# A change to a kernel

A Trainium2 kernel in Tile. Each change is traced through the code before it is run; then its result is given, and at the end why.

## The inputs

From the reference program:

~~~python
D_MODEL = 1024
BATCH = 1
SEQ = 512
DEPTH = 1
D_RNN = 1344
RNN_BLOCKS = 16
RNN_BLOCK_W = D_RNN // RNN_BLOCKS
RNN_CONV_W = 4
LRU_C = 8.0
N_HEADS = 16
N_KV = 4
HEAD_DIM = 64
GROUP = N_HEADS // N_KV
CMP_LEN = 32
CMP_STRIDE = 16
CMP_HIDDEN = 128
SEL_LEN = 64
N_SELECT = 16
WINDOW = 512
Q_BLOCK = 64
D_FF = 3 * D_MODEL
FFN_CONV_W = 3
EPS = 1e-6
NEG = -1e30
FORCE = 1e6
kernel_name = 'hybrid_rglru_nsa_convffn'
_drawn_inputs = setup_inputs
def setup_inputs(seed: int = 0) -> dict:
    key = jax.random.key(seed)
    k = jax.random.split(key, 28)
    def nrm(kk, shape, scale):
        return jax.random.normal(kk, shape, jnp.float32) * scale
    d, hd = D_MODEL, HEAD_DIM
    n_in = 2 * D_RNN + N_HEADS * hd + 6 * N_KV * hd + 3 * N_HEADS + 2 * d
    u = jax.random.uniform(k[9], (D_RNN,), jnp.float32, 0.9, 0.999)
    sg = u ** (1.0 / LRU_C)
    lam = jnp.log(sg) - jnp.log1p(-sg)
    return {
        'x': nrm(k[0], (BATCH, SEQ, d), 1.0),
        'norm1_g': 1.0 + nrm(k[1], (d,), 0.02),
        'w_in': nrm(k[2], (d, n_in), d ** -0.5),
        'rnn_conv_w': nrm(k[3], (RNN_CONV_W, D_RNN), RNN_CONV_W ** -0.5),
        'rnn_conv_b': nrm(k[4], (D_RNN,), 0.02),
        'rg_w_a': nrm(k[5], (RNN_BLOCKS, RNN_BLOCK_W, RNN_BLOCK_W), RNN_BLOCK_W ** -0.5),
        'rg_b_a': nrm(k[6], (D_RNN,), 0.02),
        'rg_w_x': nrm(k[7], (RNN_BLOCKS, RNN_BLOCK_W, RNN_BLOCK_W), RNN_BLOCK_W ** -0.5),
        'rg_b_x': nrm(k[8], (D_RNN,), 0.02),
        'lru_lambda': lam,
        'w_rnn_out': nrm(k[10], (D_RNN, d), D_RNN ** -0.5),
        'q_norm_g': 1.0 + nrm(k[11], (hd,), 0.02),
        'k_cmp_norm_g': 1.0 + nrm(k[12], (hd,), 0.02),
        'k_slc_norm_g': 1.0 + nrm(k[13], (hd,), 0.02),
        'k_win_norm_g': 1.0 + nrm(k[14], (hd,), 0.02),
        'cmp_pe_k': nrm(k[15], (CMP_LEN, hd), 0.1),
        'cmp_w1_k': nrm(k[16], (CMP_LEN * hd, CMP_HIDDEN), (CMP_LEN * hd) ** -0.5),
        'cmp_w2_k': nrm(k[17], (CMP_HIDDEN, hd), CMP_HIDDEN ** -0.5),
        'cmp_pe_v': nrm(k[18], (CMP_LEN, hd), 0.1),
        'cmp_w1_v': nrm(k[19], (CMP_LEN * hd, CMP_HIDDEN), (CMP_LEN * hd) ** -0.5),
        'cmp_w2_v': nrm(k[20], (CMP_HIDDEN, hd), CMP_HIDDEN ** -0.5),
        'w_attn_out': nrm(k[21], (N_HEADS * hd, d), (N_HEADS * hd) ** -0.5),
        'w_out': nrm(k[22], (d, d), d ** -0.5),
        'norm2_g': 1.0 + nrm(k[23], (d,), 0.02),
        'w_up': nrm(k[24], (d, 2 * D_FF), d ** -0.5),
        'ffn_conv_w': nrm(k[25], (FFN_CONV_W, 2 * D_FF), FFN_CONV_W ** -0.5),
        'ffn_conv_b': nrm(k[26], (2 * D_FF,), 0.02),
        'w_down': nrm(k[27], (D_FF, d), D_FF ** -0.5),
    }
def setup_inputs(seed=0):
    import zlib
    import numpy as np
    out = dict(_drawn_inputs(seed))
    spreads = {}
    factors = {'norm1_g': 6.662,
     'rg_b_a': 24.75,
     'rg_b_x': 8.0,
     'q_norm_g': 8.0,
     'k_cmp_norm_g': 50.155,
     'k_slc_norm_g': 8.0,
     'k_win_norm_g': 8.0,
     'cmp_pe_k': 8.0,
     'cmp_pe_v': 27.536,
     'norm2_g': 15.532,
     'ffn_conv_b': 15.375,
     'rnn_conv_b': 3.635}
    for name, (base, spread) in spreads.items():
        noise = np.random.default_rng([zlib.crc32(name.encode()), seed]).standard_normal(out[name].shape)
        drawn = base * np.exp(spread * noise) if base else spread * noise
        out[name] = jnp.asarray(drawn.astype(out[name].dtype))
    for name, factor in factors.items():
        out[name] = (out[name] * factor).astype(out[name].dtype)
    return out
~~~

## The kernel

This version passes the check below. Parts that the changes do not touch are left out, as marked.

~~~python
from contextlib import ExitStack, nullcontext
import numpy as np
import concourse.bass as bass
import concourse.tile as tile
from concourse import mybir
F32 = mybir.dt.float32
F32R = mybir.dt.float32r
I32 = mybir.dt.int32
AF = mybir.ActivationFunctionType
ALU = mybir.AluOpType
AX = mybir.AxisListType
PSUM = bass.MemoryType.PSUM
S = 512
D = 1024
D_RNN = 1344
D_FF = 3072
CH = 126
NCH = 11
NEG = -8e30
EPS = 1e-6
KO = D // 128
FC = D_FF // 128
P_G1, P_G2, P_KS, P_KW, P_KC, P_QG = 0, 8, 16, 17, 18, 19
P_CW, P_CB, P_BA, P_BX, P_LAM = 20, 64, 75, 86, 97
P_FW, P_FB = 108, 252
NP_ = 300
C_ID, C_ONE, C_MASK, C_CM, C_C01, C_BO, C_RM, C_HL = 0, 128, 256, 768, 896, 1024, 1026, 1030
NC_ = 1032
FILLS = [("q", 2), ("q", 3), ("qn", 1), ("k", 1), ("mga", 0), ("mga", 1), ("q", 4), ("q", 5), ("kf", 2), ("qn", 2),
         ("v", 1), ("mga", 2), ("q", 6), ("mga", 3), ("q", 7), ("qn", 3)]
FILLS += [("mga", 4), ("kf", 3)] + [("mga", c) for c in range(5, 8)] + [("mgr", c) for c in range(8)]
FILL_RATE = 1.8
PRO = 5
FILL_MORE = {(0, 0): 2, (0, 1): 1.5, (1, 5): 0.8, (4, 0): 0.8, (4, 1): 1.5, (4, 2): 1.2, (4, 3): 0.5, (7, 3): 1, (8, 0): 2, (12, 1): 2, (15, 1): 1}
FILL_CP = 1.2
LAG = 2
STEPS = (1, 1, 2, 2, 0, 0)
CMP_AT, CSTEP = 3, 4
MS_L0, MS_L, KL1, KL2, QN_L = 4, 3, 12, 14, 6
MS1, RT1, SQ_W = 3, 8, 4
VP0 = 4
HPRI = 200
DVE_LO = (("q", 0), ("w1v", 0))
NPL = 6
DLAST = 2
SUM_AT, SUM_RATE = 20, ((43, 1.0), (66, 2.4), (82, 16.0), (116, 2.0), (999, 3.0))
WLEAD = 2
EARLY = "mmSSSmmSSmmm"
RNN_STEPS = ("rx0 rx1 rx2 rx3 rg0 rx4 rx5 rg1 scan0 rgate0 rgate1 rg2 rgate2 rgate3 rx6 gelu0 rx7 rgate4 rgate5 rg3 "
             "scan1 rx8 rx9 rgate6 rx10 rgate7 gelu1 rgate8 rg4 rg5 scan2 rgate9 gelu2")
RNN_STEPS = [(s.rstrip("0123456789"), int(s.lstrip("abcdefghijklmnopqrstuvwxyz"))) for s in RNN_STEPS.split()]
MERGE = ("roa0 roa1 roa2 rob0 a0 a1 roa3 b0 b1 roa4 rob1 a2 b2 roa5 a3 b3 roa6 rob2 a4 b4 a5 b5 roa7 rob3 "
# ... lines 53 to 77 left out
PLAN = weight_plan()
WIDX = {(n, c): i for i, (n, c, _) in enumerate(PLAN)}
def drain(g):
    while True:
        try:
            next(g)
        except StopIteration as e:
            return e.value
def rows(c):
    return min(CH, D_RNN - CH * c)
class Kern:
    def __init__(self, tc, nc, a, out):
        self.tc, self.nc, self.a, self.out = tc, nc, a, out
        self.wpos = 0
        self.wpri = 0
        self.pool_lo = False
        self.wready = {}
        self.sum_steps = self.sums()
        self.sum_at = SUM_AT
        self.sum_done = NPL - 1
        self.rp2 = None
    def wtiles(self, rp=None, one=True):
        one = one and rp is not None
        raw = (rp or self.wp).tile([128, 1024], F32, name="wraw", bufs=1 if one else 2)
        hi = self.wp.tile([128, 1024], F32R, name="whi", bufs=3)
        lo = self.wp.tile([128, 1024], F32R, name="wlo", bufs=3)
        return raw, hi, lo
    def _wprep(self, i, rp=None, pri=None):
        nc = self.nc
        name, c, n = PLAN[i]
        more = self.rp2 if rp is None and i % 2 else None
        if name == "w2":
            raw = self.ea.tile([128, n], F32, name="w2r")
            hi, lo = (self.wp.tile([128, 1024], F32R, name=t, bufs=3) for t in ("whi", "wlo"))
        else:
            raw, hi, lo = self.wtiles(rp or more, more is None)
        w = self.a["w"][i, :, :n]
        if name in ("u1", "u2", "u3"):
            while self.sum_done < c:
                next(self.sum_steps)
            s = lambda n: self.ws[c][32 * n:32 * n + 32].rearrange("r (p x) -> (r p) x", p=4)
            q = {"u1": ((0, 512, w[:, 0:512]), (512, 1024, s(3))),
                 "u2": ((0, 512, s(0)), (512, 1024, s(1))),
                 "u3": ((0, 512, s(2)), (512, 1024, w[:, 512:1024]))}[name]
        else:
            q = ((0, n, w),)
        for o, e, src in q:
            dma = nc.sync.dma_start(raw[:, o:e], src)
        while self.sum_at <= i:
            with self.tc.issue_after(dma.ins):
                next(self.sum_steps, None)
            self.sum_at += next(r for n, r in SUM_RATE if self.sum_at < n)
        with self.tc.high_priority(self.wpri if pri is None else pri):
            self.last_hi = nc.scalar.copy(hi[:, :n], raw[:, :n])
            if self.pool_lo and (name, c) not in DVE_LO:
                for o in range(0, n, 256):
                    e = slice(o, min(o + 256, n))
                    nc.gpsimd.tensor_sub(lo[:, e], raw[:, e], hi[:, e].bitcast(F32))
            else:
                e = 512 if name == "rob" else n
                nc.vector.tensor_sub(lo[:, :e], raw[:, :e], hi[:, :e].bitcast(F32))
        if name == "rob":
            r = rows(NCH - 1)
            b = lambda x: x[:r, 512:].rearrange("p (m b c) -> p m b c", m=2, b=2)[:, :, 1]
            with self.tc.high_priority(HPRI):
                nc.vector.tensor_sub(b(hi), b(raw), b(hi).bitcast(F32))
        if name == "rg" and n == 1024:
            x = hi[:, 512:]
            with self.tc.high_priority(HPRI):
                nc.scalar.activation(x, x.bitcast(F32), AF.Copy, scale=self.cc[:, C_HL:C_HL + 1])
                nc.vector.scalar_tensor_tensor(x, lo[:, 512:].bitcast(F32), self.cc[:, C_HL + 1:C_HL + 2],
                                               x.bitcast(F32), ALU.mult, ALU.add)
        self.wready[(name, c)] = (hi, lo)
    def w(self, name, c, ahead=1):
        i = WIDX[(name, c)]
        while self.wpos <= min(i + ahead, len(PLAN) - 1):
            self._wprep(self.wpos)
            self.wpos += 1
        return self.wready.pop((name, c))
    def mm3(self, ps, wt, cols, rhs, first, last, rows=128):
        nc = self.nc
        wh, wl = (w[:rows, cols] for w in wt)
        xh, xl = (x[:rows] for x in rhs)
        nc.tensor.matmul(ps, wh, xh, start=first, stop=False)
        nc.tensor.matmul(ps, wh, xl, start=False, stop=False)
        nc.tensor.matmul(ps, wl, xh, start=False, stop=last)
    def proj_g(self, name, c):
        wt = self.w(name, c)
        ps = self.mmps()
        for k in range(KO):
            self.mm3(ps, wt, slice(128 * k, 128 * k + 128), (self.xh[:, k], self.xl[:, k]), k == 0, k == KO - 1)
            yield
        return ps
    def mmps(self):
        if self.early is None:
            return self.ps.tile([128, S], F32, name="mm", bufs=self.mmb)
        tag = EARLY[self.early]
        self.early += 1
        return self.ps.tile([128, S], F32, name="em", tag={"m": "mm", "S": "S"}[tag], bufs={"m": 2, "S": 3}[tag])
    def proj(self, name, c):
        return drain(self.proj_g(name, c))
    def split(self, hi, lo, src):
        self.nc.scalar.copy(hi, src)
        self.nc.vector.tensor_sub(lo, src, hi.bitcast(F32))
    def rsqrt(self, y, m, t):
        v = self.nc.vector
        v.tensor_scalar(y.bitcast(I32), m.bitcast(I32), -0.5, 1597463007.0, op0=ALU.mult, op1=ALU.add)
        v.tensor_mul(t, y, y)
        v.tensor_mul(t, t, m)
        v.scalar_tensor_tensor(t, t, -10.0 / 3, t, ALU.add, ALU.mult)
        v.scalar_tensor_tensor(y, t, 5.0, y, ALU.add, ALU.mult)
        v.tensor_mul(t, y, y)
        v.scalar_tensor_tensor(t, t, -0.5 * (3.0 / 8) ** 3, m, ALU.mult, ALU.mult)
        v.scalar_tensor_tensor(y, t, 1.5 * 3.0 / 8, y, ALU.add, ALU.mult)
    def norm_in(self, k, x, gcol):
        nc = self.nc
        g = self.pp[:, gcol + k:gcol + k + 1]
        nc.scalar.activation(self.xh[:, k], x, AF.Copy, scale=g)
        return nc.vector.scalar_tensor_tensor(self.xl[:, k], x, g, self.xh[:, k].bitcast(F32), ALU.mult, ALU.subtract)
    def norm_sq(self, k, x, pool):
        nc = self.nc
        if k == 0:
            self.sqa = pool.tile([128, S], F32, name="sqa")
            nc.scalar.activation(self.sqa, x, AF.Square)
        else:
            sq = pool.tile([128, S], F32, name="sq", bufs=2)
            nc.scalar.activation(sq, x, AF.Square)
            nc.gpsimd.tensor_tensor(self.sqa, self.sqa, sq, ALU.add)
    def build(self):
        tc, nc, a = self.tc, self.nc, self.a
        tp = lambda name, **kw: tc.tile_pool(name=name, bufs=1, reuse_waits="tile", **kw)
        L = ExitStack()
        with L:
            L.enter_context(tp("rpad", side="right")).tile([128, 56], F32, name="rpad")
# ... lines 212 to 214 left out
            drp = self.drp = L.enter_context(tc.tile_pool(name="drp", bufs=1, space=bass.MemoryType.DRAM))
            self.mg = {}
            for n in ("mga", "mgr"):
                for c in range(8):
                    self.mg[n, c] = drp.tile([128, S], F32, name=f"{n}{c}")
            self.pp = self.cst.tile([128, NP_], F32, name="pp")
            self.cc = self.cst.tile([128, NC_], F32, name="cc")
            self.ones = self.cst.tile([128, 128], F32R, name="ones")
            self.rstd = self.cst.tile([128, S], F32, name="rstd")
            self.rstdt = self.cst.tile([128, 4], F32, name="rstdt")
            nc.scalar.dma_start(self.pp, a["pp"])
            self.ident = self.cc[:, C_ID:C_ID + 128]
            self.xh = xp.tile([128, KO, S], F32R, name="xh")
            self.xl = xp.tile([128, KO, S], F32R, name="xl")
            R2 = ExitStack()
            with R2:
                with tp("at") as self.at, ExitStack() as at_ps, tc.manual_schedule(engines={mybir.EngineType.PE}):
# ... lines 232 to 234 left out
                    with tp("ea1", side="right") as self.ea:
                        pss = self.norm1()
                    with tp("ea2", side="right") as self.ea:
                        self.before_heads(pss)
                    self.early = None
                    otp = R2.enter_context(tp("otp", side="right"))
                    self.ot = otp.tile([128, KO, S], F32, name="ot")
# ... lines 242 to 251 left out
                self.ma = mgp.tile([128, KO, S], F32, name="ma")
                PB = ExitStack()
# ... lines 254 to 257 left out
            with tp("hgp", side="right") as self.hgp:
                self.hgh, self.hgl = {}, {}
                self.wpri = HPRI
                with tp("rnn") as self.rn:
                    self.rnn()
                self.wpri = 0
                with tp("mrg") as self.mr:
                    self.mh = self.mr.tile([128, KO, S], F32R, name="mh")
                    self.ml = self.mr.tile([128, KO, S], F32R, name="ml")
                    self.merge()
                    self.xn = mgp.tile([128, KO, S], F32, name="xn", tag="ma")
# ... lines 269 to 272 left out
    def run(self, g):
        while True:
            try:
                next(g)
            except StopIteration as e:
                return e.value
            self.tick()
    def norm1(self):
# ... lines 281 to 284 left out
        x = at.tile([128, KO, S], F32, name="x")
        msp = self.ps.tile([128, S], F32, name="msp", tag="O", bufs=1)
        warm = self.ea.tile([128, S], F32R, name="warm")
        nc.vector.memset(warm.bitcast(F32), 0.0)
        wt = [self.wtiles(), self.wtiles()]
        n = 256
        c = [slice(n * j, n * j + n) for j in range(4)]
        for j in range(4):
            for i in range(2):
                nc.sync.dma_start(wt[i][0][:, c[j]], a["w"][i, :, c[j]])
                nc.sync.dma_start(x[:, 2 * j + i], a["x"][:, 2 * j + i])
        for _ in range(10):
            nc.tensor.matmul(msp, warm[:, 0:128], warm, start=True, stop=True)
        nc.vector.memset(self.ones.bitcast(F32), 1.0)
        pss = [self.mmps() for _ in range(2)]
        for j in range(4):
            for i in range(2):
                k = 2 * j + i
                raw, hi, lo = wt[i]
                self.split(hi[:, c[j]], lo[:, c[j]], raw[:, c[j]])
                xl = self.norm_in(k, x[:, k], P_G1)
                if i == 1:
                    for kk in (k - 1, k):
                        for ps, w in zip(pss, wt):
                            self.mm3(ps, w[1:], slice(128 * kk, 128 * kk + 128), (self.xh[:, kk], self.xl[:, kk]),
                                     kk == 0, kk == KO - 1)
# ... lines 311 to 314 left out
        sqa = at.tile([128, S], F32, name="sqa")
        for k in range(KO):
            if k == SQ_W:
                self._wprep(3)
                self.wpos = 4
            sq = sqa if k == 0 else at.tile([128, S], F32, name="sq", bufs=3)
            with self.tc.issue_after(self.last_hi.ins):
                nc.scalar.activation(sq, x[:, k], AF.Square)
            if k:
                with self.tc.issue_after(xl.ins):
                    nc.vector.tensor_tensor(sqa, sqa, sq, ALU.add)
        self.rstd2t = self.cst.tile([128, 4], F32, name="rstd2t")
        e = at.tile([128, 4, 128], F32, name="rse")
        def token_rstd():
            ms = msp[:, 0:8].rearrange("p (t c) -> p t c", t=4)
            for t in range(4):
                nc.tensor.matmul(ms[:, t], sqa[:, 128 * t:128 * t + 128], self.cc[:, C_ONE:C_ONE + 2],
                                 start=True, stop=True)
            m = at.tile([128, 4], F32, name="rsm")
            w = at.tile([128, 4], F32, name="rsw")
            with self.tc.high_priority(HPRI):
                nc.vector.tensor_scalar(m, ms[:, :, 0], 1.0 / D, EPS, op0=ALU.mult, op1=ALU.add)
                self.rsqrt(self.rstdt, m, w)
                nc.scalar.copy(e, self.rstdt.rearrange("p (t o) -> p t o", o=1).to_broadcast([128, 4, 128]))
            nc.vector.scalar_tensor_tensor(self.rstd2t, self.rstdt, 1.0 / 64, self.rstdt, ALU.mult, ALU.mult)
        def row_rstd():
            pt = self.ps.tile([128, S], F32, name="T", bufs=2)
            for t in range(4):
                nc.tensor.transpose(pt[:, 128 * t:128 * t + 128], e[:, t], self.ident)
            with self.tc.high_priority(HPRI):
                nc.scalar.copy(self.rstd, pt)
        self.later(KO + MS1, token_rstd)
        self.later(KO + RT1, row_rstd)
        for c in range(2):
            pss.append(self.run(self.proj_g("vc", c)))
        return pss
    def before_heads(self, pss):
        nc, at = self.nc, self.at
        self.gkq = self.cst.tile([128, 3], F32, name="gkq")
        nc.vector.tensor_scalar(self.gkq, self.pp[:, P_KS:P_KS + 3], self.pp[:, P_QG:P_QG + 1], None, op0=ALU.mult)
        self.G = at.tile([128, 4, 48], F32, name="G")
        self.kfull, self.kraw, self.qs, self.rq, self.V, self.qms = {}, {}, {}, {}, {}, {}
        self.compress_in("k", pss[:2])
        self.compress_in("v", pss[2:])
# ... lines 359 to 362 left out
        for g in range(2):
            for x in range(2):
                self.later(1, lambda g=g, x=x: self.k_fin(g, x))
        self.run(self.compress_hid("v"))
        self.run(self.q_proj(1))
        self.later(4, lambda: self.q_norm(0))
        v = self.v_pair0()
        for _ in range(VP0):
# ... lines 371 to 373 left out
        self.run(v)
    def later(self, n, f, short=False):
        self.queue.append([n, f, short])
    def tick(self):
        for e in self.queue:
            e[0] -= 1
        self.due(0 if self.gather else len(self.queue))
    def due(self, n):
        while self.queue and self.queue[0][0] <= 0 and (n or not self.queue[0][2]):
            n -= self.queue[0][2]
            self.queue.pop(0)[1]()
    def short_ps(self, shape):
        tag, n = ("S", 3) if self.gather else ("T", 2)
        return self.ps.tile(shape, F32, name="sp", tag=tag, bufs=n)
    def heads(self):
# ... lines 389 to 391 left out
        def fill(n):
            due[0] += n
            while due[0] >= 1:
                due[0] -= 1
                next(fills, None)
                self.tick()
# ... lines 398 to 408 left out
        def mid():
            self.due(1)
            next(cs, None)
        for h in range(16):
            nx = self.scores(h + 1) if h < 15 else iter(())
            at = self.attend(h, cur, mid)
            for step, ns in enumerate(STEPS):
                if step == (CSTEP if h else CSTEP + 1) and h % 4 == 0:
                    self.cmp_probs(h // 4)
                    fill(FILL_CP)
                if step == CMP_AT and h % 4 == 3 and h < 15:
                    cs = self.cmp_scores(h // 4 + 1)
                next(at, None)
# ... lines 422 to 429 left out
    def fills(self):
        nc = self.nc
        for kind, c in FILLS:
            if kind == "q":
                yield from self.q_proj(c)
            elif kind == "qn":
                self.later(QN_L, lambda c=c: self.q_norm(c))
            elif kind == "k":
                yield from self.k_pair(c)
            elif kind == "kf":
                self.later(1, lambda c=c: self.k_fin(c, 0))
                self.later(4, lambda c=c: self.k_fin(c, 1))
            elif kind == "v":
                yield from self.v_pair(c)
            else:
                ps = yield from self.proj_g(kind, c)
                g = self.mgo.tile([128, S], F32, name="mgo", bufs=2)
                if kind == "mga":
                    nc.scalar.copy(g, ps)
                else:
                    nc.vector.tensor_mul(g, ps, self.rstd)
                nc.sync.dma_start(self.mg[kind, c], g)
    def compress_in(self, kind, pss):
        nc, at = self.nc, self.ea
        f = at.tile([128, 4, 8, 35], F32, name="cf", bufs=1)
        nc.sync.dma_start(f[:, :, :, 32:35], self.a["pe" + kind])
        for c in range(2):
            ps = pss[c]
            pv = ps.rearrange("p (q m s) -> p s m q", q=32, m=8, s=2)
            rv = self.rstd.rearrange("p (q m s) -> p s m q", q=32, m=8, s=2)
            for g in range(2):
                for par in range(2):
                    o = slice(64 * par, 64 * par + 64)
                    i = slice(64 * g, 64 * g + 64)
                    nc.vector.tensor_tensor(f[o, 2 * c + g, :, 0:32], pv[i, par], rv[i, par], ALU.mult)
        ch = at.tile([128, 2, 4, 8, 35], F32R, name="ch" + kind, tag="ch", bufs=2)
        flat = lambda t: t.rearrange("p g m q -> p (g m q)")
        setattr(self, "ch" + kind, ch)
        def rest():
            with nullcontext() if kind == "k" else self.tc.issue_after(self.last_sq.ins):
                nc.scalar.copy(flat(ch[:, 0]), flat(f))
            nc.vector.tensor_sub(flat(ch[:, 1]), flat(f), flat(ch[:, 0]).bitcast(F32))
        if kind == "k":
            rest()
        else:
            self.later(2 * KO + 1, rest)
    def compress_hid(self, kind):
        nc, at = self.nc, self.ea
        ch = getattr(self, "ch" + kind)
        ps = self.mmps()[:, 0:272].rearrange("p (s g i) -> p s g i", s=2, g=4)
        for m in range(16):
            if m % 8 == 0:
                wh, wl = self.w("w1" + kind, m // 8)
            col = slice(128 * (m % 8), 128 * (m % 8) + 128)
            q = m // 8
            nc.tensor.matmul(ps.rearrange("p s g i -> p (s g) i"), wh[:, col],
                             ch[:, :, :, m % 8, q:q + 34].rearrange("p s g i -> p (s g) i"),
                             start=(m == 0), stop=False)
            nc.tensor.matmul(ps[:, 0], wl[:, col], ch[:, 0, :, m % 8, q:q + 34],
                             start=False, stop=(m == 15))
            if m % 3 == 2:
                yield
        t = at.tile([128, 4, 34], F32, name="ct", bufs=2)
        nc.scalar.copy(t, ps[:, 1])
        nc.vector.tensor_add(t, t, ps[:, 0])
        b = at.tile([128, 1], F32, name="cb", bufs=2)
        nc.vector.tensor_copy(b, t[:, 0, 32:33])
        hid = at.tile([128, 4, 32], F32, name="hid" + kind)
        nc.scalar.activation(hid, t[:, :, 0:32], AF.Gelu_apprx_tanh, bias=b)
        if kind == "k":
            self.hk = at.tile([128, 2, 128], F32R, name="hk")
            self.split(self.hk[:, 0], self.hk[:, 1], hid.rearrange("p g i -> p (g i)"))
        else:
            self.hv = [at.tile([128, 4, 4, 32], F32R, name=n) for n in ("hv", "hvl")]
            h4 = hid.rearrange("p g (o i) -> p g o i", o=1).to_broadcast([128, 4, 4, 32])
            with self.tc.high_priority(HPRI):
                nc.scalar.copy(self.hv[0], h4)
                nc.vector.tensor_sub(self.hv[1], h4, self.hv[0].bitcast(F32))
    def compress_out(self):
# ... lines 509 to 511 left out
        ps = self.mmps()[:, 0:256].rearrange("p (g d) -> p g d", g=4)
# ... lines 513 to 518 left out
        self.vc2 = keep.tile([128, 2, 4, 64], F32R, name="vc2")
        self.split(self.vc2[:, 0], self.vc2[:, 1], ps)
        yield
        ps = self.mmps()[:, 0:128]
        self.mm3(ps, (w2h, w2l), slice(0, 128), (hk[:, 0], hk[:, 1]), True, True)
        kc = at.tile([128, 128], F32, name="kcn")
        k2 = at.tile([128, 128], F32, name="kc2")
        y = at.tile([128, 128], F32, name="kcy")
        t = at.tile([128, 128], F32, name="kct")
        nc.scalar.copy(kc, ps)
        nc.scalar.activation(k2, ps, AF.Square)
        self.kcs = keep.tile([128, 4, 2, 32], F32R, name="kcs")
        def rest():
            ms = self.ps.tile([128, 128], F32, name="T", bufs=2)
            nc.tensor.matmul(ms, self.cc[:, C_ONE:C_ONE + 128], k2, start=True, stop=True)
            nc.vector.tensor_scalar(k2, ms, 1.0 / 128, EPS, op0=ALU.mult, op1=ALU.add)
            self.rsqrt(y, k2, t)
            nc.vector.scalar_tensor_tensor(kc, kc, self.gkq[:, 2:3], y, ALU.mult, ALU.mult)
            kv = kc.rearrange("p (g i) -> p g i", g=4)
            self.split(self.kcs[:, :, 0], self.kcs[:, :, 1], kv)
        self.later(2, rest)
    def head_ms(self, ps, dst):
        nc, at = self.nc, self.at
        sq = at.tile([128, S], F32, name="hsq", tag="scr", bufs=2)
        with self.tc.high_priority(HPRI):
            self.last_sq = nc.scalar.activation(sq, ps, AF.Square)
        def rest():
            ms = self.short_ps([128, 4, 2])
            for t in range(4):
                nc.tensor.matmul(ms[:, t], sq[:, 128 * t:128 * t + 128], self.cc[:, C_BO:C_BO + 2], start=True, stop=True)
            nc.vector.tensor_copy(dst, ms)
        self.later(self.ms_l, rest, True)
    def head_rms(self, dst, msb, n, post):
        nc, at = self.nc, self.at
        bc = lambda t: t.rearrange("p (t o) -> p t o", o=1).to_broadcast([128, 4, n])
        y = at.tile([128, 4, n], F32, name="rmy", bufs=2)
        t = at.tile([128, 4, n], F32, name="rmt", bufs=2)
        nc.vector.tensor_tensor(msb, msb, bc(self.rstd2t), ALU.mult)
        nc.vector.tensor_scalar(msb, msb, EPS, None, op0=ALU.add)
        self.rsqrt(y, msb, t)
        nc.vector.scalar_tensor_tensor(dst, y, post, bc(self.rstdt), ALU.mult, ALU.mult)
    def k_pair(self, p):
        nc, at = self.nc, self.at
        raws = []
        msb = at.tile([128, 4, 4], F32, name="kms", bufs=2)
        for x, name in enumerate(("ks", "kw")):
            ps = yield from self.proj_g(name, p)
            raw = at.tile([128, S], F32, name="kraw", bufs=2)
            self.head_ms(ps, msb[:, :, 2 * x:2 * x + 2])
            nc.scalar.copy(raw, ps)
            raws.append(raw)
        rk = at.tile([128, 4, 4], F32, name="rk", bufs=2)
        def scale(x):
            pb = self.short_ps([128, S])
            for t in range(4):
                nc.tensor.transpose(pb[:, 128 * t:128 * t + 128], es[x][:, t].rearrange("p g o -> p (g o)"), self.ident)
            nc.vector.scalar_tensor_tensor(raws[x], raws[x], self.gkq[:, x:x + 1], pb, ALU.mult, ALU.mult)
        def chain():
            self.head_rms(rk, msb, 4, 1.0)
            expand(0)
        def expand(x):
            es[x] = at.tile([128, 4, 2, 64], F32, name="rke", tag="scr", bufs=2)
            for t in range(4):
                nc.scalar.copy(es[x][:, t], rk[:, t, 2 * x:2 * x + 2].rearrange("p (g o) -> p g o", o=1)
                                      .to_broadcast([128, 2, 64]))
        es = {}
        self.later(4, chain)
        self.later(KL1, lambda: scale(0), True)
        self.later(KL1, lambda: expand(1))
        self.later(KL2, lambda: scale(1), True)
        self.kraw[p] = raws
    def k_fin(self, g, x):
        nc, at = self.nc, self.at
        if x == 0:
            self.kfull[g] = tuple(at.tile([128, 2, S], F32R, name=n, bufs=2) for n in ("kh", "kl"))
# ... lines 594 to 596 left out
        o = slice(64 - i.start, 128 - i.start)
        with self.tc.issue_after(self.last_exp.ins) if g == 3 else nullcontext():
            nc.scalar.copy(kh[i, x], raw[i])
            nc.vector.tensor_sub(kl[i, x], raw[i], kh[i, x].bitcast(F32))
            nc.scalar.copy(kh[o, x], kh[i, x].bitcast(F32))
            nc.vector.tensor_copy(kl[o, x], kl[i, x].bitcast(F32))
    def q_proj(self, c):
        nc, at = self.nc, self.at
        ps = yield from self.proj_g("q", c)
        if c % 2 == 0:
            self.qms[c // 2] = at.tile([128, 4, 4], F32, name="qms", bufs=2)
        self.head_ms(ps, self.qms[c // 2][:, :, 2 * (c % 2):2 * (c % 2) + 2])
        for g in range(2):
            q = at.tile([128, S], F32R, name="qs", bufs=8)
            i = slice(64 * g, 64 * g + 64)
            o = slice(64 - 64 * g, 128 - 64 * g)
            nc.scalar.copy(q[i], ps[i])
            nc.vector.tensor_sub(q[o], ps[i], q[i].bitcast(F32))
            self.qs[2 * c + g] = q
    def q_norm(self, g):
        rq = self.at.tile([128, 4, 4], F32, name="rq", bufs=2)
        self.head_rms(rq, self.qms[g], 4, 0.125)
        self.rq[g] = rq
    def v_pair0(self):
        nc, at = self.nc, self.at
        n, kk = 304, 3
        pss = [self.ps.tile([128, n], F32, name="v0", tag=t, bufs=b) for t, b in (("S", 3), ("S", 3), ("O", 1), ("S", 3))]
        for k in range(KO):
            if k % kk == 0:
                wh, wl = self.w("v0", k // kk)
            col = slice(n * (k % kk), n * (k % kk) + n)
            for ts in ((range(4),) if k % kk == 0 else (range(2), range(2, 4))):
                for x, w in ((self.xh, wh), (self.xl, wh), (self.xh, wl)):
                    for t in ts:
                        nc.tensor.matmul(pss[t], x[:, k, 128 * t:128 * t + 128], w[:, col], start=(k == 0 and x is self.xh and w is wh),
                                         stop=(k == KO - 1 and w is wl))
                yield
                if len(ts) == 4:
                    yield
        for t in range(4):
            nc.scalar.activation(self.G[:, t], pss[t][:, 256:304], AF.Copy, scale=self.rstdt[:, t:t + 1])
            self.v_split(0, t, pss[t])
        nc.scalar.activation(self.G, self.G, AF.Exp, scale=-1.0)
        nc.vector.tensor_scalar(self.G, self.G, 1.0, None, op0=ALU.add)
        nc.vector.reciprocal(self.G, self.G)
        gc = self.G.rearrange("p t (h x) -> p x t h", x=3)[:, 0]
        any_block = self.cc[:, C_C01:C_C01 + 128].rearrange("p (t i) -> p t i", t=4)[:, :, 0:1]
        nc.vector.tensor_tensor(gc, gc, any_block.to_broadcast([128, 4, 16]), ALU.mult)
    def v_split(self, p, t, ps):
        nc = self.nc
        rs = self.rstdt[:, t:t + 1]
        v = self.at.tile([128, 4, 128], F32R, name="v", bufs=8)
        pv = ps[:, 0:256].rearrange("p (a d) -> p a d", a=4)
        nc.scalar.activation(v[:, :, 0:64], pv, AF.Copy, scale=rs)
        nc.vector.scalar_tensor_tensor(v[:, :, 64:128], pv, rs, v[:, :, 0:64].bitcast(F32), ALU.mult, ALU.subtract)
        self.V[(p, t)] = v
    def v_pair(self, p):
        nc, at = self.nc, self.at
        n, kk = 256, 4
        ws = [self.w(f"v{p}", j, ahead=0) for j in range(2)]
        for t in range(4):
            ps = self.ps.tile([128, n], F32, name="mm", bufs=self.mmb)
            for k in range(KO):
                wh, wl = ws[k // kk]
                col = slice(n * (k % kk), n * (k % kk) + n)
                tok = slice(128 * t, 128 * t + 128)
# ... lines 663 to 668 left out
    def cmp_scores(self, g):
        nc, at = self.nc, self.at
        s = self.hd.tile([128, 4, 4, 32], F32, name="cs", bufs=1)
        lo = self.hd.tile([128, 4, 4, 32], F32, name="cl", bufs=1)
        for r2 in range(2):
            ps = self.ps.tile([128, 2, 4, 64], F32, name="S", bufs=3)
# ... lines 675 to 686 left out
        m = self.hd.tile([128, 16], F32, name="cmx", bufs=2)
        nc.vector.tensor_reduce(m, s3, axis=AX.X, op=ALU.max)
        b16 = lambda t: t.rearrange("p (a o) -> p a o", o=1).to_broadcast([128, 16, 32])
        rqt = self.hd.tile([128, 4, 4], F32, name="rqt", bufs=2)
# ... lines 691 to 694 left out
        sm = self.hd.tile([128, 16], F32, name="csm", bufs=2)
# ... lines 696 to 700 left out
        p = self.hd.tile([128, 4, 4, 32], F32, name="cl", bufs=1)
# ... lines 702 to 704 left out
    def cmp_probs(self, g):
        nc, at = self.nc, self.at
        p = self.cp
        T = self.ps.tile([128, S], F32, name="T", bufs=2)
        for t in range(4):
            nc.tensor.transpose(T[:, 128 * t:128 * t + 128], p[:, t].rearrange("p r i -> p (r i)"), self.ident)
        self.pc = [self.hd.tile([128, S], F32R, name=f"cp{r}", bufs=1) for r in range(2)]
# ... lines 712 to 717 left out
        self.vcp = self.hd.tile([128, 2, 128], F32R, name="vcp", bufs=1)
# ... lines 719 to 721 left out
    def scores(self, h):
# ... lines 723 to 728 left out
        mx = self.hd.tile([128, 2, 4], F32, name="mx", bufs=2)
        sm = self.hd.tile([128, 2, 4], F32, name="sm", bufs=2)
        bs = self.hd.tile([128, 2, 4], F32, name="bs", bufs=2)
        s = {}
        for i, xs in ((0, (0, 1)), (1, (0, 1)), (2, (0,)), (3, (0,)), (2, (1,)), (3, (1,))):
# ... lines 734 to 736 left out
            ps = self.ps.tile([128, len(xs), n], F32, name="S", bufs=3)
            nc.tensor.matmul(ps, qt, kh[:, xs[0]:xs[-1] + 1, 0:n], start=True, stop=False)
            nc.tensor.matmul(ps, qt, kl[:, xs[0]:xs[-1] + 1, 0:n], start=False, stop=True)
            for x in xs:
                s[i, x] = self.hd.tile([128, n], F32, name=f"s{i}", bufs=4)
# ... lines 742 to 756 left out
    def attend(self, h, s, mid):
        nc, at = self.nc, self.at
        g, p = h // 4, h // 8
        if h == 0:
            self.hd.tile([128, 48], F32, name="hpad")
        O = self.ps.tile([128, S], F32, name="O", bufs=1)
        first = [True]
        def pv(lhsT, rhs, q0, last=False):
            for n, r in enumerate(rhs):
                nc.tensor.matmul(O[:, q0:S], lhsT, r, start=first[0], stop=(last and n == len(rhs) - 1))
                first[0] = False
        pend = []
        for bank in ([(0, 0)], [(0, 1), (0, 3)], [(1, 1), (1, 3)], [(1, 0)], [(0, 2), (1, 2)]):
            T = self.ps.tile([128, S], F32, name="T", bufs=2)
# ... lines 771 to 775 left out
            th = self.hd.tile([128, S], F32R, name="pth", bufs=5)
            tl = self.hd.tile([128, S], F32R, name="ptl", bufs=5)
# ... lines 778 to 799 left out
        t = at.tile([128, S], F32, name="olo", tag="scr", bufs=2)
        nc.scalar.copy(t[0:64], O[64:128])
        nc.vector.tensor_tensor(self.ot[o, h // 2], O[0:64], t[0:64], ALU.add)
    def out_split(self, otl):
        self.oh = otl.tile([128, KO, S], F32R, name="oh")
        self.ol = otl.tile([128, KO, S], F32R, name="ol")
        for k in range(KO):
            self.split(self.oh[:, k], self.ol[:, k], self.ot[:, k])
    def renorm(self, k):
        nc = self.nc
        x = self.xr.tile([128, S], F32, name="xr", bufs=2)
        nc.sync.dma_start(x, self.a["x"][:, k])
        nc.vector.tensor_mul(x, x, self.rstd)
        self.norm_in(k, x, P_G1)
    def attn_out(self):
# ... lines 815 to 820 left out
        for m in range(8):
            wt = self.w("ao", m)
            ps = self.ps.tile([128, S], F32, name="mm", bufs=self.mmb)
# ... lines 824 to 829 left out
            if m == 3:
                with self.tc.issue_after(ins):
                    self.c8 = self.lru_c8()
                    self.npw = self.cst.tile([128, 3 * FC + 8], F32, name="npw")
# ... lines 834 to 837 left out
    def tab(self, *args, **kw):
        with self.tc.issue_after(self.last_tab.ins):
            self.last_tab = self.nc.scalar.activation(*args, **kw)
    def lru_exp(self):
        lam = self.pp[:, P_LAM:P_LAM + NCH]
        self.lt = self.cst.tile([128, NCH], F32, name="lt")
        self.ly = self.cst.tile([128, NCH], F32, name="ly")
        self.nc.vector.tensor_scalar(self.lt, lam, -1.0, None, op0=ALU.mult)
        self.nc.vector.tensor_tensor(self.lt, self.lt, lam, ALU.max)
        self.tab(self.ly, self.lt, AF.Exp, scale=-1.0)
    def lru_c8(self):
        nc = self.nc
        lam = self.pp[:, P_LAM:P_LAM + NCH]
        c8 = self.cst.tile([128, NCH], F32, name="c8")
        t, y = self.lt, self.ly
        s = self.cst.tile([128, NCH], F32, name="ls")
# ... lines 854 to 867 left out
    def rnn(self):
# ... lines 869 to 872 left out
        gs = {NCH - 1: self.hgp.tile([128, S], F32, name="g", tag=f"l{NCH - 1}")}
        def rx(c):
            ps = self.proj("rx", c)
            u = rn.tile([128, S + 32], F32, name="u", bufs=2)[:, 0:S + 3]
# ... lines 877 to 880 left out
            xc = rn.tile([128, S], F32, name="xc", bufs=6)
# ... lines 882 to 884 left out
            xch = rn.tile([128, S], F32R, name="xch", bufs=5)
            xcl = rn.tile([128, S], F32R, name="xcl", bufs=5)
            self.split(xch, xcl, xc)
            if (c ^ 1) < NCH:
                st[c ^ 1] = rn.tile([128, S], F32R, name="st", bufs=4)
# ... lines 890 to 893 left out
        def gates(t, xs):
# ... lines 895 to 898 left out
            for o in range(n)[::-1]:
                for gi in range(2):
                    pss[o, gi] = self.ps.tile([128, S], F32, name="mm", bufs=self.mmb)
                    b = gi * n + o
                    self.mm3(pss[o, gi], wt, slice(128 * b, 128 * b + 128), xs[o][1:], True, n == 1, rows(2 * t + o))
            for o in range(n)[::-1]:
# ... lines 905 to 910 left out
                r = rn.tile([128, S], F32, name="r", bufs=6)
                iv = self.hgp.tile([128, S], F32, name="iv", tag=f"h{c}")
# ... lines 913 to 917 left out
        def scan(batch):
            av = {}
            for c, r, iv in batch:
                av[c] = rn.tile([128, S], F32, name="a", bufs=4)
                self.tab(av[c], r, AF.Exp, scale=c8[:, c:c + 1])
                self.tab(r, r, AF.Tanh, scale=c8[:, c:c + 1])
                tm = rn.tile([128, S], F32, name="tm", bufs=2)
# ... lines 925 to 931 left out
        def rgate(c):
            ps = self.proj("rgate", c)
            gs[c] = self.hgp.tile([128, S], F32, name="g", tag=f"l{c}")
            if c < 8:
                self.last_g = nc.scalar.copy(gs[c], ps)
            else:
                with self.tc.high_priority(HPRI):
                    self.last_g = nc.vector.tensor_copy(gs[c], ps)
            o = 64 + 2 * c
            nc.gpsimd.dma_start(gs[NCH - 1][o:o + 2], gs[c][126:])
        def gelu(cs):
            for c in cs:
                n = rows(c)
                self.tab(gs[c][:n], gs[c][:n], AF.Gelu_apprx_tanh)
                hg = rn.tile([128, S], F32, name="hg", bufs=2)
                nc.vector.tensor_mul(hg[:n], gs[c][:n], hc[c][:n])
                self.hgh[c] = self.hgp.tile([128, S], F32R, name="hgh", tag=f"h{c}")
                self.hgl[c] = self.hgp.tile([128, S], F32R, name="hgl", tag=f"l{c}")
                self.split(self.hgh[c][:n], self.hgl[c][:n], hg[:n])
                if c == NCH - 1:
                    self.hgb = self.hgp.tile([128, S], F32R, name="hgb")
# ... lines 953 to 968 left out
    def merge(self):
        nc, mr = self.nc, self.mr
        sg, ps = {}, {}
        def part(m, w, cs):
            for i, c in enumerate(cs):
                self.mm3(ps[m], w, slice(128 * i, 128 * i + 128), (self.hgh[c], self.hgl[c]), c == 0, False, CH)
        def early(m):
            sg[m] = mr.tile([128, S], F32, name="sg", bufs=5)
            nc.sync.dma_start(sg[m], self.mg["mgr", m])
            w = self.w("roa", m)
            self.tab(sg[m], sg[m], AF.Sigmoid)
            ps[m] = self.ps.tile([128, S], F32, name="mm", bufs=self.mmb)
            part(m, w, range(8))
# ... lines 982 to 999 left out
    def w_out(self):
        nc, mr = self.nc, self.mr
        for m in range(8):
            wt = self.w("wo", m)
            ps = self.ps.tile([128, S], F32, name="mm", bufs=self.mmb)
            for k in range(KO):
                self.mm3(ps, wt, slice(128 * k, 128 * k + 128), (self.mh[:, k], self.ml[:, k]), k == 0, k == KO - 1)
            xr = mr.tile([128, S], F32, name="xr", bufs=2)
# ... lines 1008 to 1016 left out
        ps = [self.proj("up", 0)]
        ms = self.ps.tile([128, S], F32, name="misc")[:, 0:8].rearrange("p (t c) -> p t c", t=4)
# ... lines 1019 to 1021 left out
        small = lambda n: mr.tile([128, 4], F32, name=n)
        m, y, w = small("rsm"), small("rsy"), small("rsw")
        e = mr.tile([128, 4, 128], F32, name="rse")
# ... lines 1025 to 1029 left out
        with self.tc.high_priority(HPRI):
            pt = self.ps.tile([128, S], F32, name="mm", bufs=self.mmb)
# ... lines 1032 to 1036 left out
    def sums(self):
        nc, a = self.nc, self.a
        self.ws = {}
        def first(j, h):
            if h == 0:
                self.ws[j] = self.drp.tile([128, 2048], F32, name=f"ws{j}")
            o = slice(64 * h, 64 * h + 64)
            nc.sync.dma_start(self.ws[j][o], a["wi"][j, o])
        def add(j, o, src):
            nc.gpsimd.dma_start(self.ws[j][o], src, accum_op=ALU.add, max_dma_last_dim=8192)
# ... lines 1047 to 1060 left out
    def ffn(self):
# ... lines 1062 to 1064 left out
        f = [ff.tile([128, 8, S], F32, name="f0")]
        fs = lambda j: f[j // 8][:, j % 8]
        npw = self.npw
        def conv(src, c, neg=False):
            tap = lambda j: npw[:, j * FC + c - FC:j * FC + c - FC + 1] if neg else pc(P_FW, j * nu + c)
            y = ff.tile([128, S], F32, name="y", bufs=4)
            nc.scalar.activation(y, src, AF.Identity, bias=pc(P_FB, c), scale=tap(2))
            for j in (1, 0):
                n = 2 - j
                nc.vector.scalar_tensor_tensor(y[:, n:], src[:, 0:S - n], tap(j), y[:, n:], ALU.mult, ALU.add)
            return y
        def plain(c):
            ps = self.up0.pop(0) if self.up0 else self.proj("up", c)
            nc.vector.tensor_mul(ps, ps, self.rstd)
            return conv(ps, c)
        def gated(j, yg, yv):
            nc.gpsimd.tensor_mul(fs(j), yg, yv)
        SB = {}
        ff.tile([128, 8], F32, name="opad")
        def op(name, src):
            SB[name] = [ff.tile([128, 4, 256], F32R, name=name + h) for h in ("h", "l")]
            self.split(*SB[name], src)
        def prep(x, tmp):
# ... lines 1088 to 1093 left out
            t = lambda: tmp.tile([128, 4, 256], F32, name="t", bufs=3)
# ... lines 1095 to 1115 left out
        def prod(ps, w, o, name, start=False):
            for k in range(4):
                c = slice(o + 128 * k, o + 128 * k + 128)
                xh, xl = (x[:, k] for x in SB[name])
                nc.tensor.matmul(ps, w[0][:, c], xh, start=start and k == 0, stop=False, skip_group_check=True)
                nc.tensor.matmul(ps, w[0][:, c], xl, start=False, stop=False, skip_group_check=True)
                nc.tensor.matmul(ps, w[1][:, c], xh, start=False, stop=(k == 3), skip_group_check=True)
        def seed(j):
            r0 = self.ps.tile([128, S], F32, name="mm", bufs=self.mmb)
            r1 = self.ps.tile([128, S], F32, name="mm", bufs=self.mmb)
# ... lines 1126 to 1132 left out
            with self.tc.high_priority(HPRI):
                ad = ff.tile([128, S], F32, name="ad", bufs=2)
                ac = ff.tile([128, 256], F32, name="ac", bufs=2)
# ... lines 1136 to 1141 left out
        def rest(j, r0, r1):
            w = self.w("u3", j, WLEAD)
            prod(r0[:, 256:512], w, 0, "b22")
            prod(r0[:, 0:256], w, 512, "b21")
            w = self.w("u4", j, WLEAD)
            prod(r1[:, 0:256], w, 0, "t4")
            yg = conv(r0, j)
            nc.scalar.activation(yg, yg, AF.Gelu_apprx_tanh)
            gated(j, yg, conv(r1, FC + j, True))
        with self.tc.tile_pool(name="xt", bufs=1, reuse_waits="tile") as xt:
            x = xt.tile([128, KO, S], F32, name="xs")
# ... lines 1153 to 1161 left out
        f += [self.xp.tile([128, 8, S], F32, name="f" + t, tag=t) for t in ("xh", "xl")]
        ff.tile([128, 56], F32, name="fpad")
        with self.tc.tile_pool(name="fd", bufs=1, reuse_waits="tile") as fd:
# ... lines 1165 to 1171 left out
    def down(self, fd, fs):
        nc = self.nc
        ps = [self.ps.tile([128, S], F32, name="mm", bufs=self.mmb) for _ in range(7)]
        ps.append(self.ps.tile([128, S], F32, name="misc"))
        ops = {}
        def get(k):
            w = self.w("dn", k, 2 if k < 2 else 1)
            h, l = (fd.tile([128, S], F32R, name=n, bufs=4) for n in ("fh", "fl"))
            nc.scalar.copy(h, fs(k))
            with self.tc.issue_after(self.last_sum.ins):
                nc.vector.tensor_sub(l, fs(k), h.bitcast(F32))
            ops[k] = (w, (h, l))
        def mm(m, k, c=slice(0, S)):
            w, x = ops[k]
            self.mm3(ps[m][:, c], w, slice(128 * m, 128 * m + 128), [t[:, c] for t in x], k == 0, k == FC - 1 and c.stop == S)
        get(0)
        get(1)
        for ms in (range(0, 4), range(4, 8)):
# ... lines 1190 to 1198 left out
        for m in range(8):
            o = self.ff.tile([128, S], F32, name="y", bufs=4)
# ... lines 1201 to 1207 left out
def lay_out(i):
# ... lines 1209 to 1216 left out
    def kmaj(w):
        return w.reshape(-1, 128, w.shape[1]).transpose(1, 0, 2)
# ... lines 1219 to 1222 left out
    def gate_block(w, co, ci):
        z = np.zeros((128, 128), f)
        for n in range(16):
            a0, a1 = max(84 * n, chans[ci].start), min(84 * n + 84, chans[ci].stop)
            b0, b1 = max(84 * n, chans[co].start), min(84 * n + 84, chans[co].stop)
            if a0 < a1 and b0 < b1:
                z[a0 - chans[ci].start:a1 - chans[ci].start, b0 - chans[co].start:b1 - chans[co].start] = \
                    w[n, a0 - 84 * n:a1 - 84 * n, b0 - 84 * n:b1 - 84 * n]
        return z
    def up(c):
        return kmaj(np.asarray(i["w_up"])[:, 128 * c:128 * c + 128])
    W = np.zeros((len(PLAN), 128, 1024), f)
# ... lines 1235 to 1300 left out
    for col, n in ((P_KS, "k_slc_norm_g"), (P_KW, "k_win_norm_g"), (P_KC, "k_cmp_norm_g"), (P_QG, "q_norm_g")):
        pp[:, col] = np.tile(np.asarray(i[n]), 2)
# ... lines 1303 to 1329 left out
    def pe_pad(pe):
        p = np.asarray(pe).reshape(2, 8, 2, 64).transpose(2, 3, 1, 0).reshape(128, 1, 8, 2)
        z = np.zeros((128, 4, 8, 3), f)
        z[..., :2] = p
        return z
# ... lines 1335 to 1338 left out
def kernel(**inputs):
# ... lines 1340 to 1343 left out
    aps = {k: nc.dram_tensor("in_" + k, v.shape, mybir.dt.from_np(v.dtype), kind="ExternalInput").ap()
           for k, v in arrays.items()}
    out = nc.dram_tensor("out_0", (128, KO, S), F32, kind="ExternalOutput").ap()
# ... lines 1347 to 1352 left out
~~~

## The check

Each version is built for the chip and then run in the instruction-level simulator with its race detector on. The run must end, and the outputs must be finite and agree with the reference within bounds. A version can fail by a data race, a semaphore race, a deadlock, NaN or inf, wrong values, a read of memory that it has not written, or a refusal by the build. The simulator fills memory that was never written with NaN and refuses most reads of bytes that still belong to an earlier tile. Tile gives a tile its slot at its first write; tiles of one tag take their slots in the order in which the code first writes them, while other ready work may be reordered; a deadlock over slots is found when the kernel is built. The race detector takes semaphore waits and drains, with what follows from them, as order. Queue order serves between TensorE's matmuls and transposes, except in the row-tile case below; on another engine it does not order a compute instruction's write after an earlier compute instruction's read, whatever the distance. It also counts as data races, when nothing orders them, two engines on one PSUM bank and 32-partition quadrant, reads included; two matmuls from different row tiles of one tiling mode into one bank and quadrant; and two Pool instructions in which different Q7 cores both read or both write the same 16 partitions, the cores being counted from each operand's start partition. A wait on an engine's compute instruction covers its earlier compute instructions. Most reads of SBUF or PSUM bytes last written under another tensor's name are refused, padding included.

## Change 1, to the kernel above

~~~diff
--- before.py
+++ after.py
@@ -37,7 +37,7 @@
 STEPS = (1, 1, 2, 2, 0, 0)
 CMP_AT, CSTEP = 3, 4
 MS_L0, MS_L, KL1, KL2, QN_L = 4, 3, 12, 14, 6
-MS1, RT1, SQ_W = 3, 8, 4
+MS1, RT1, SQ_W = 3, 9, 4
 VP0 = 4
 HPRI = 200
 DVE_LO = (("q", 0), ("w1v", 0))
@@ -305,9 +305,11 @@
                 xl = self.norm_in(k, x[:, k], P_G1)
                 if i == 1:
                     for kk in (k - 1, k):
-                        for ps, w in zip(pss, wt):
-                            self.mm3(ps, w[1:], slice(128 * kk, 128 * kk + 128), (self.xh[:, kk], self.xl[:, kk]),
-                                     kk == 0, kk == KO - 1)
+                        o = slice(128 * kk, 128 * kk + 128)
+                        for n, (x2, y) in enumerate(((1, self.xh), (1, self.xl), (2, self.xh))):
+                            for ps, w in zip(pss, wt):
+                                nc.tensor.matmul(ps, w[x2][:, o], y[:, kk], start=(kk + n == 0),
+                                                 stop=(kk == KO - 1 and n == 2))
                 if k == KO - 1:
                     self._wprep(2, self.ea, 20)
                     nc.sync.dma_start(self.cc, a["cc"])
@@ -495,7 +497,8 @@
         b = at.tile([128, 1], F32, name="cb", bufs=2)
         nc.vector.tensor_copy(b, t[:, 0, 32:33])
         hid = at.tile([128, 4, 32], F32, name="hid" + kind)
-        nc.scalar.activation(hid, t[:, :, 0:32], AF.Gelu_apprx_tanh, bias=b)
+        with self.tc.issue_after(self.last_rke.ins) if kind == "k" else nullcontext():
+            nc.scalar.activation(hid, t[:, :, 0:32], AF.Gelu_apprx_tanh, bias=b)
         if kind == "k":
             self.hk = at.tile([128, 2, 128], F32R, name="hk")
             self.split(self.hk[:, 0], self.hk[:, 1], hid.rearrange("p g i -> p (g i)"))
@@ -546,7 +549,8 @@
             ms = self.short_ps([128, 4, 2])
             for t in range(4):
                 nc.tensor.matmul(ms[:, t], sq[:, 128 * t:128 * t + 128], self.cc[:, C_BO:C_BO + 2], start=True, stop=True)
-            nc.vector.tensor_copy(dst, ms)
+            with self.tc.high_priority(HPRI):
+                nc.vector.tensor_copy(dst, ms)
         self.later(self.ms_l, rest, True)
     def head_rms(self, dst, msb, n, post):
         nc, at = self.nc, self.at
@@ -578,9 +582,8 @@
             expand(0)
         def expand(x):
             es[x] = at.tile([128, 4, 2, 64], F32, name="rke", tag="scr", bufs=2)
-            for t in range(4):
-                nc.scalar.copy(es[x][:, t], rk[:, t, 2 * x:2 * x + 2].rearrange("p (g o) -> p g o", o=1)
-                                      .to_broadcast([128, 2, 64]))
+            self.last_rke = nc.scalar.copy(es[x], rk[:, :, 2 * x:2 * x + 2].rearrange("p t (g o) -> p t g o", o=1)
+                                           .to_broadcast([128, 4, 2, 64]))
         es = {}
         self.later(4, chain)
         self.later(KL1, lambda: scale(0), True)
~~~

### Trace

1. The hunks in order.
- `RT1` 8 to 9: `row_rstd` (PSUM tag `T`, writes `self.rstd`) is queued with count `KO + RT1` = 17 instead of 16.
- `norm1`: the matmuls into `pss[0]`, `pss[1]` (both tag `mm`, from `EARLY[0:2]` = "mm") are interleaved; start and stop flags are rewritten.
- `compress_hid`: the Gelu for kind "k" goes under `issue_after(self.last_rke.ins)`, a new name.
- `head_ms.rest`: `tensor_copy(dst, ms)` gets `high_priority(HPRI)`.
- `expand`: four ScalarE copies of `[128, 2, 64]` into `es[x]` (tag `scr`, 2 slots) become one copy of `[128, 4, 2, 64]`, stored as `self.last_rke`.

2. `RT1`: does `row_rstd` still fire before `self.rstd` is first read? The queue holds `token_rstd` at 8 + 3 = 11 and `row_rstd` at 17. `norm1` then runs `self.run(self.proj_g("vc", c))` for c = 0, 1. `proj_g` yields once per k, 8 times. `run` ticks after each `next(g)` that returns, and the ninth `next` raises `StopIteration` and returns with no tick. Each projection gives 8 ticks, 16 in all.
- Tick 11: `token_rstd` fires.
- Tick 16: the old count 16 reaches 0 and `row_rstd` fires at the last tick, which fits the passing constant exactly.
- With 17 the entry stands at 1 when `norm1` returns.

3. Does anything tick between the return of `norm1` and the first read? `build` calls `pss = self.norm1()` and next `self.before_heads(pss)` with only a pool change in between. `before_heads` writes `gkq`, makes `G` and some dicts, then calls `self.compress_in("k", pss[:2])` and `self.compress_in("v", pss[2:])`. Neither calls `tick`, `due` or `run`; the "v" case only appends `rest` with `later(2 * KO + 1, rest)`. Lines 311 to 314 of `norm1` are left out, but they come before the two `later` calls and cannot lower these counts. The first tick after that lies in lines 359 to 362 (left out) or in `self.run(self.compress_hid("v"))`, both after `compress_in`.

4. The read. `compress_in` builds `rv = self.rstd.rearrange(...)` and issues `nc.vector.tensor_tensor(f[o, 2 * c + g, :, 0:32], pv[i, par], rv[i, par], ALU.mult)`. First trip: kind "k", c = 0, g = 0, par = 0 reads `rstd` partitions 0 to 63, the even tokens. Middle trip: c = 1, g = 0, par = 1 reads partitions 0 to 63, the odd tokens. Last trip: kind "v", c = 1, g = 1, par = 1 reads partitions 64 to 127. That makes 16 reads in all. `self.rstd` is made in `build` by `self.cst.tile([128, S], F32, name="rstd")`, and the only printed writer before that point in the program is `nc.scalar.copy(self.rstd, pt)` in `row_rstd`. That copy is now traced after all 16 reads. Dependencies follow the traced order of accesses, so the reads have no producer, and the later copy becomes a write that waits for them. The reads therefore take bytes that nobody has written under the name `rstd`. Since a tile gets its slot at its first write, the tile is also read before it owns a slot; how the builder treats that case is not in the printed lines.

5. Does any instruction order rescue it? `tc.manual_schedule(engines={PE})` keeps TensorE in code order, which puts the four transposes into `T` later, behind matmuls traced after `compress_in`. Whether those include `compress_hid("k")`, which consumes `chk`, split from `f`, rests on left-out lines. No edge makes the `f` multiplies wait for the copy. On every schedule the multiplies go first or are unordered with it, and `rstd` holds unwritten bytes when they run.

6. The `norm1` matmuls. `w` is `(raw, hi, lo)`, so `w[1]` is hi and `w[2]` is lo. The three pairs are hi·xh, hi·xl, lo·xh, the same as in `mm3`. For kk = 0: n = 0 gives `start=True` on both `pss[0]` and `pss[1]`; n = 1, 2 give False. For kk = 3: `kk + n` is 3, 4, 5, no start. For kk = 7: `stop` on n = 2 for each accumulator. The weight columns 128·kk lie in `c[j]` with j = kk // 2, split for both i before `i == 1` issues them. Can one start clear the other group's bits? The Trainium skill, in "PSUM — Partial Sum Buffer", states that a starting matmul clears the written-bits only in the 2 KiB bank that holds its output. Each tile is `[128, 512]` fp32, a whole bank, and tag `mm` has `bufs=2`, so the two groups sit in separate banks. All operands span 128 partitions, so there are no row tiles. Each accumulator sees the same sum order as before.

7. `self.last_rke`: is it set when `compress_hid("k")` reaches the Gelu? It is set in `expand`, which `chain` calls from `later(4, chain)` in `k_pair`. The calls of `k_pair(0)` and `compress_hid("k")` stand in lines 359 to 362, left out, so the order cannot be read. If `expand` has run, the edge points to an earlier ScalarE copy whose inputs (`rk`, a `scr` slot) do not come from `hid`, and no cycle shows in the printed lines. If it has not run, tracing stops on a missing attribute. One more effect of step 2: `row_rstd` now fires at the first tick of that region and stands ahead of the "v" `rest` in the queue, which it does not delay.

8. The merged copy in `expand`. The source is `rk[:, :, 2x:2x+2]`, for x = 0 columns 0:2 and for x = 1 columns 2:4, shape `[128, 4, 2]`, rearranged to `[128, 4, 2, 1]` and broadcast to `[128, 4, 2, 64]`. Its free steps are 4, 1, 0, three free dims, and the destination is contiguous, 512 fp32 per partition, 2 KiB as before. `head_rms` writes all of `rk` before `expand(0)`. `scale(x)` reads `es[x][:, t]` for t = 0 to 3, all covered by the one write. The count and order of `scr` tiles are unchanged, and both operands are SBUF fp32 on ScalarE.

9. The priority on `tensor_copy(dst, ms)`. It reads `ms`, a PSUM tile of tag `S` or `T`, after the four matmuls that write it, and writes a slice of `kms` or `qms`. The data edges stay, and the copy only moves earlier among ready VectorE work, which frees the bank sooner.

10. Weighing. The certain fault is in steps 2 to 5: 16 ticks against a count of 17 puts the first writer of `rstd` behind its first readers, on every schedule. It is met early, at the first multiply of `compress_in("k")`. A stop at build, through the unset `last_rke` or through a read of a tile with no slot, is possible but rests on unprinted lines. NaN in `f` would follow only if the read itself were let through. The forecast is a failure by a read of `rstd` before it was written.

Verdict before the run: it reads memory that it has not written, or goes out of bounds (chance of passing: 3 in 100).

### Result

The version read memory that it had not written, or went out of bounds.

~~~text
RuntimeError: Attempt to read data for sbuf tensor rstd_89 (id: 9) accessed memory that's uninitialized
~~~

## Trying a fix

Steps 2 to 5 of the trace found this fault: `rstd_89` is `self.rstd`, and with `RT1` at 9 the count 17 outlasts the 16 ticks of `norm1`, so `row_rstd` is traced after the first reads in `compress_in`. The repair has to bring the count back within 16; only that number is at fault.

~~~diff
--- before.py
+++ after.py
@@ -38,5 +38,5 @@
 CMP_AT, CSTEP = 3, 4
 MS_L0, MS_L, KL1, KL2, QN_L = 4, 3, 12, 14, 6
-MS1, RT1, SQ_W = 3, 9, 4
+MS1, RT1, SQ_W = 3, 8, 4
 VP0 = 4
 HPRI = 200
~~~

With `RT1` at 8, `row_rstd` fires on tick 16, inside `norm1`, so the copy into `self.rstd` precedes every read of it in the trace. The interleaved matmuls keep separate banks, and the merged copy fills the same bytes. The remaining risk is `self.last_rke`, which must be set before the Gelu of kind "k" in left-out lines, and an `issue_after` edge that closes a slot cycle. The run got past the build, which makes these unlikely. Chance of passing: 90 in 100.

The patched version passed the check.

The run confirms that the fault lay in the count. It tests the other hunks together, so none is proven alone, and the patched version was not run on a chip. The patch cures the fault and gives up the longer delay of `row_rstd`. "The repair has to bring the count back within 16" is too strong: what is needed is that the copy be traced before the reads.

## Why change 1 failed

The rule comes from the code: `later(n, f)` runs `f` only after `n` ticks, and a read gets its order from writes traced before it. Before the change the count `KO + RT1` ran out on the last tick of the second `self.run(self.proj_g("vc", c))`, just before `before_heads`. That alone protected the multiplies on `rv[i, par]`. A chip would be harmed too (not run): the code scales `f` by whatever those bytes held, and `chk` and `chv` are split from `f`.

The trace in hindsight. Steps 2 to 4 decided it. Step 5's placing of the transposes relative to `compress_hid("k")` rested on left-out lines, and the finding does not depend on it. Step 7 left open whether `last_rke` is set in time; the patched version keeps that line and passes, which settles that it is. The result settles step 4's doubt: the build accepts this read of a tile traced before its first write, and the simulator refuses it.

To carry over. When a delay constant of a deferred-call queue is raised, count the ticks that occur between the `later` call and the first traced reader of what the deferred call writes. A count that equals the available ticks exactly has no room for one more.
